# A change to a kernel

A Trainium2 kernel in raw Bass. Each change is traced through the code before it is run; then its result is given, and at the end why.

## The inputs

From the reference program:

~~~python
D_MODEL = 2048
BATCH = 1
SEQ = 512
DEPTH = 1
N_MIXERS = 2
NSA_HEADS = 16
NSA_GROUPS = 4
NSA_HEAD_DIM = 128
NSA_REP = NSA_HEADS // NSA_GROUPS
CMP_LEN = 32
CMP_STRIDE = 16
SEL_BLOCK = 64
N_SELECT = 16
WINDOW = 512
Q_BLOCK = 128
NSA_IN = NSA_HEADS * NSA_HEAD_DIM + 6 * NSA_GROUPS * NSA_HEAD_DIM + 3 * NSA_HEADS
ML_HEADS = 8
ML_V_DIM = D_MODEL // ML_HEADS
ML_QK_DIM = ML_V_DIM // 2
ML_CHUNK = 64
ML_IN = 2 * ML_HEADS * ML_QK_DIM + 2 * ML_HEADS * ML_V_DIM + 2 * ML_HEADS
D_FF = -(-8 * D_MODEL // (3 * 256)) * 256
EPS = 1e-6
NEG_INIT = -1e30
kernel_name = 'hybrid_nsa_mlstm_swiglu_trunk'
_drawn_inputs = setup_inputs
def setup_inputs(seed: int = 0) -> dict:
    key = jax.random.key(seed)
    ks = jax.random.split(key, 24)
    n_nsa = sum(1 for i in range(DEPTH) if i % N_MIXERS == 0)
    n_ml = sum(1 for i in range(DEPTH) if i % N_MIXERS == 1)
    dh = NSA_HEAD_DIM
    f32 = jnp.float32
    def nrm(k, shape, scale):
        return jax.random.normal(k, shape, f32) * scale
    f_bias = jnp.linspace(3.0, 6.0, ML_HEADS, dtype=f32)
    b_if = jnp.concatenate([nrm(ks[14], (n_ml, ML_HEADS), 0.1),
                            f_bias[None, :] + nrm(ks[15], (n_ml, ML_HEADS), 0.1)], axis=-1)
    return {
        'x': nrm(ks[0], (BATCH, SEQ, D_MODEL), 1.0),
        'norm_mix_g': 1.0 + nrm(ks[1], (DEPTH, D_MODEL), 0.02),
        'norm_ffn_g': 1.0 + nrm(ks[2], (DEPTH, D_MODEL), 0.02),
        'nsa_w_in': nrm(ks[3], (n_nsa, D_MODEL, NSA_IN), D_MODEL ** -0.5),
        'nsa_b_gate': nrm(ks[4], (n_nsa, 3 * NSA_HEADS), 0.1),
        'nsa_q_norm_g': 1.0 + nrm(ks[5], (n_nsa, dh), 0.02),
        'nsa_k_norm_g': 1.0 + nrm(ks[6], (n_nsa, 3, dh), 0.02),
        'nsa_cmp_pos': nrm(ks[7], (n_nsa, 2, CMP_LEN, dh), 0.1),
        'nsa_cmp_w1': nrm(ks[8], (n_nsa, 2, CMP_LEN * dh, dh), (CMP_LEN * dh) ** -0.5),
        'nsa_cmp_b1': nrm(ks[9], (n_nsa, 2, dh), 0.02),
        'nsa_cmp_w2': nrm(ks[10], (n_nsa, 2, dh, dh), dh ** -0.5),
        'nsa_w_out': nrm(ks[11], (n_nsa, NSA_HEADS * dh, D_MODEL), (NSA_HEADS * dh) ** -0.5),
        'ml_w_in': nrm(ks[12], (n_ml, D_MODEL, ML_IN), D_MODEL ** -0.5),
        'ml_b_if': b_if,
        'ml_out_norm_g': 1.0 + nrm(ks[13], (n_ml, ML_HEADS * ML_V_DIM), 0.02),
        'ml_w_out': nrm(ks[16], (n_ml, ML_HEADS * ML_V_DIM, D_MODEL), (ML_HEADS * ML_V_DIM) ** -0.5),
        'ffn_w_gate': nrm(ks[17], (DEPTH, D_MODEL, D_FF), D_MODEL ** -0.5),
        'ffn_w_up': nrm(ks[18], (DEPTH, D_MODEL, D_FF), D_MODEL ** -0.5),
        'ffn_w_down': nrm(ks[19], (DEPTH, D_FF, D_MODEL), D_FF ** -0.5),
    }
def setup_inputs(seed=0):
    import zlib
    import numpy as np
    out = dict(_drawn_inputs(seed))
    spreads = {}
    factors = {'norm_mix_g': 8.0,
     'norm_ffn_g': 3.832,
     'nsa_b_gate': 7.011,
     'nsa_q_norm_g': 8.0,
     'nsa_k_norm_g': 8.0,
     'nsa_cmp_b1': 8.0}
    for name, (base, spread) in spreads.items():
        noise = np.random.default_rng([zlib.crc32(name.encode()), seed]).standard_normal(out[name].shape)
        drawn = base * np.exp(spread * noise) if base else spread * noise
        out[name] = __import__('jax').numpy.asarray(drawn.astype(out[name].dtype))
    for name, factor in factors.items():
        out[name] = (out[name] * factor).astype(out[name].dtype)
    return out
~~~

## The kernel

This version passes the check below. Parts that the changes do not touch are left out, as marked.

~~~python
import concourse.bass as bass
from concourse import mybir
from contextlib import ExitStack
P = 128
S, D = 512, 2048
HEADS, GROUPS, DH = 16, 4, 128
REP = HEADS // GROUPS
CMP_LEN, CMP_STRIDE = 32, 16
N_CMP = (S - CMP_LEN) // CMP_STRIDE + 1
CPAD = 32
SEL_BLOCK, N_SELECT, WINDOW = 64, 16, 512
D_FF = 5632
EPS = 1e-6
MASKED = -2.0 ** 100
FLOOR = -2.0 ** 66
TT = S // P
KD = D // P
# ... lines 18 to 22 left out
RAW, RING = 2, 4
CMP_UNITS = 12
T0 = 2 * CMP_UNITS
P0, P_UNITS = T0 + 2, 16
A0 = P0 + GROUPS * P_UNITS
B0 = A0 + 24
F0, F_UNITS = B0 + 8, 24
# ... lines 30 to 43 stand in the diff
    ACT, ALU, AX = mybir.ActivationFunctionType, mybir.AluOpType, mybir.AxisListType
    NC4 = N_CMP * GROUPS
    ctx = ExitStack()
    with ctx:
        def sb(name, shape, dt=f32):
            return ctx.enter_context(nc.sbuf_tensor(name, shape, dt))
        def over(name, shape, at, dt=f32):
            return nc.alloc_sbuf_tensor_at(name, shape, dt, offset=at)
        def sem(name):
            return ctx.enter_context(nc.semaphore(name))
        hTh, hTl = sb("hTh", [P, KD, S], f32r), sb("hTl", [P, KD, S], f32r)
# ... lines 55 to 57 left out
        ot = x_rows[:, :, :].rearrange("p t d -> p (t d)").rearrange("p (h s) -> p h s", s=S)
        x2 = x_rows
        q_at = nc.sbuf_base
        qh, ql = sb("qh", [P, REP, S], f32r), sb("ql", [P, REP, S], f32r)
        kh, kl = sb("kh", [P, 2, S], f32r), sb("kl", [P, 2, S], f32r)
        vh, vl = sb("vh", [P, TT, 2 * DH], f32r), sb("vl", [P, TT, 2 * DH], f32r)
# ... lines 64 to 66 left out
        h_rows = over("h_rows", [P, 2, TT, 512], q_at)
        mTh, mTl = over("mTh", [P, 4, S], q_at + 16 * 1024, f32r), over("mTl", [P, 4, S], q_at + 24 * 1024, f32r)
        stage_at = nc.sbuf_base
        kst, vst = sb("kst", [P, 2, S]), sb("vst", [P, 2, S])
# ... lines 71 to 77 stand in the diff
        ident, ident16 = sb("ident", [P, P]), sb("ident16", [P, P], bf16)
        inv128 = sb("inv128", [P, P])
# ... lines 80 to 96 stand in the diff
        rqs, rqn = sb("rqs", [P, REP * TT]), sb("rqn", [P, REP * TT])
        krr = sb("krr", [P, 8])
        ss, rr = sb("ss", [P, 16]), sb("rr", [P, 4])
        cmx, csum = sb("cmx", [P, REP * TT]), sb("csum", [P, REP * TT])
        nmax, nb, sums, wgt = (sb(n, [P, 2]) for n in ("nmax", "nb", "sums", "wgt"))
        ps = ctx.enter_context(nc.psum_tensor("ps", [P, 8, S], f32))
        def bank(b):
            return ps[:, b, :]
# ... lines 105 to 107 left out
        x2_loaded = sem("x2_loaded")
        raw_loaded = [sem(f"raw_loaded{i}") for i in range(RAW)]
        hi_ready, lo_ready, units_used = sem("hi_ready"), sem("lo_ready"), sem("units_used")
# ... lines 111 to 121 left out
        vst_ready, ksq_ready, kst_ready, ksum_done = sem("vst_ready"), sem("ksq_ready"), sem("kst_ready"), sem("ksum_done")
        k_den, k_root, kdiag_ready, kb_done, k_norm = (sem(n) for n in ("k_den", "k_root", "kdiag_ready", "kb_done", "k_norm"))
        q_hi, q_lo, qsq_ready, qsum_done = sem("q_hi"), sem("q_lo"), sem("qsq_ready"), sem("qsum_done")
        q_den, rqn_ready, k_hi, k_lo, v_hi, v_lo = (sem(n) for n in ("q_den", "rqn_ready", "k_hi", "k_lo", "v_hi", "v_lo"))
        group_ready, cs_done, cs_ready, c_exp, pc_ready = (sem(n) for n in ("group_ready", "cs_done", "cs_ready", "c_exp", "pc_ready"))
        trc_done, ptc_ready = sem("trc_done"), sem("ptc_ready")
        s_done, nb_ready, exp_done, p_ready = sem("s_done"), sem("nb_ready"), sem("exp_done"), sem("p_ready")
        tr_done, pt_hi, pt_lo, pv_done, o_ready = (sem(n) for n in ("tr_done", "pt_hi", "pt_lo", "pv_done", "o_ready"))
        ot_hi, ot_lo, own_hi, own_lo = sem("ot_hi"), sem("ot_lo"), sem("own_hi"), sem("own_lo")
        x2a_added, x2b_added, x2_sq = sem("x2a_added"), sem("x2b_added"), sem("x2_sq")
# ... lines 132 to 138 left out
        w_up_v = w_up[0].rearrange("(q k p) c -> q p k c", k=4, p=P)
        w1_v = cmp_w1[0].rearrange("t (j l p) c -> t j p l c", l=8, p=P)
        w_out_v = w_out[0].rearrange("(q k p) c -> q p k c", k=4, p=P)
# ... lines 142 to 149 stand in the diff
            def done(self, ins):
                ins.then_inc(vector_done, 1)
                self.local += 1
            def settle(self):
                wait(self.eng, vector_done, self.base + self.local, self.per, self.i)
            def enter(self, i, per):
                self.base += self.local
                self.local, self.per, self.i = 0, per, i
            def leave(self, turns):
# ... lines 159 to 164 stand in the diff
            def unit(n, halves, per=0, i=0):
                if n >= RAW:
                    wait(sp, lo_ready, n - RAW + 1, per, i)
                for dst, src in halves:
                    sp.dma_start(dst, src).then_inc(raw_loaded[n % RAW], 16)
            def k_halves(n, src, k):
                dst = raw[:, n % RAW, :].rearrange("p (k c) -> p k c", k=k)
                return [(dst[:, a:a + k // 2, :], src[:, a:a + k // 2, :]) for a in (0, k // 2)]
            def column_halves(n, src_a, src_b):
                dst = raw[:, n % RAW, :].rearrange("p (k c) -> p k c", k=4)
# ... lines 175 to 229 left out
        def _(pool):
            pool.dma_start(rows[0:64, :], cmp_pos[0].rearrange("t l d -> (t l) d")).then_inc(rows_loaded, 16)
            pool.dma_start(rows[64:66, :], cmp_b1[0]).then_inc(rows_loaded, 16)
            pool.dma_start(rows[66:67, :], q_g).then_inc(rows_loaded, 16)
            pool.dma_start(rows[67:70, :], k_g[0]).then_inc(rows_loaded, 16)
            pool.memset(ident[:, :], 0.0).then_inc(zeroed, 1)
            pool.memset(causal[:, :], 0.0).then_inc(zeroed, 1)
            pool.memset(causal_cmp[:, :, :], 0.0).then_inc(zeroed, 1)
            pool.memset(inv128[:, :], 1.0 / P).then_inc(zeroed, 1)
            pool.memset(neg_half[:, :], -0.5).then_inc(zeroed, 1)
            pool.memset(kch[:, :, :].bitcast(f32), 0.0).then_inc(zeroed, 1)
            pool.memset(kcl[:, :, :].bitcast(f32), 0.0).then_inc(zeroed, 1)
# ... lines 242 to 247 left out
            pool.affine_select(out=causal_cmp[:, :, :], in_=causal_cmp[:, :, :], compare_op=ALU.is_ge,
                               fill=MASKED, base=-(CMP_LEN - 1), pattern=[[P, TT], [-CMP_STRIDE, CPAD]],
                               channel_multiplier=1).then_inc(consts_ready, 1)
            pool.dma_start(bgate[:, :], b_gate.to_broadcast([P, NG])).then_inc(bgate_loaded, 16)
            pool.dma_start(w2[:, :, :], cmp_w2[0].rearrange("t p d -> p t d")).then_inc(w2_loaded, 16)
            def inverse_root(ap, done):
                n, m = ap.shape
                pool.tensor_tensor(ap, ap, neg_half[0:n, 0:1].to_broadcast([n, m]), ALU.pow).then_inc(done, 1)
            for t in range(TT):
                pool.wait_ge(rms_den, t + 1)
                inverse_root(rr[:, t:t + 1], rms_root)
            pool.wait_ge(kc_den, 1)
            inverse_root(krr[0:NC4, 0:1], kc_root)
# ... lines 261 to 268 stand in the diff
            pool.wait_ge(ot_lo, OWN // 2)
            pool.dma_start(x2[:, :, :], x[0].rearrange("(t p) d -> p t d", p=P)).then_inc(x2_loaded, 16)
            pool.dma_start(gain_row[:, :], ffn_g.to_broadcast([P, D])).then_inc(gain2_loaded, 16)
# ... lines 272 to 274 left out
        def _(act):
            def copy(dst, src):
                return nc.scalar.activation(dst, src, ACT.Copy)
            def square(dst, src):
                return nc.scalar.activation(dst, src, ACT.Square)
            def split(n, per=0, i=0):
                wait(act, raw_loaded[n % RAW], 32 * (n // RAW + 1), 32 * per // RAW, i)
                if n >= RING:
                    wait(act, units_used, n - RING + 1, per, i)
                copy(wh[:, n % RING, :], raw[:, n % RAW, :]).then_inc(hi_ready, 1)
# ... lines 285 to 327 left out
            def values_out(per, i, p):
                wait(act, units_used, P0 + 4, per, i)
                for b in range(2):
                    copy(vst[:, b, :], bank(6 + b)).then_inc(vst_ready, 1)
            def keys_out(per, i, p):
                wait(act, units_used, P0 + 8, per, i)
                for b in range(2):
                    square(sq[:, b, :], bank(6 + b)).then_inc(ksq_ready, 1)
            def queries_out(per, i, p, h0):
                wait(act, units_used, P0 + 12 + 2 * h0, per, i)
                if h0 == 0:
                    wait(act, kb_done, 2, 2, p)
                else:
                    wait(act, qsum_done, 1, 2, p)
                for h in (h0, h0 + 1):
                    copy(qh[:, h, :], bank(6 + h - h0)).then_inc(q_hi, 1)
                    square(sq[:, h - h0, :], bank(6 + h - h0)).then_inc(qsq_ready, 1)
            def keys_split(p):
                wait(act, k_norm, 2, 2, p)
                copy(kh[:, :, :], kst[:, :, :]).then_inc(k_hi, 1)
            def values_split(p):
                wait(act, vst_ready, 2, 2, p)
                copy(vh[:, :, :].rearrange("p t c -> p (t c)"), vst[:, :, :].rearrange("p a s -> p (a s)"))\
                    .then_inc(v_hi, 1)
            for u in range(P_UNITS):
# ... lines 353 to 356 left out
                if u == 11:
                    queries_out(0, 0, 0, 0)
                if u == 15:
                    queries_out(0, 0, 0, 2)
                split(P0 + u + RING)
# ... lines 362 to 408 stand in the diff
                        if j == K_AT:
# ... lines 410 to 425 stand in the diff
                    copy(hTh[:, 4 * c + kk, :], bank(kk + 4 * (c == 3))).then_inc(h2T_hi, 1)
            for c in range(4):
                split(B0 + 2 * c + RING)
                split(B0 + 2 * c + 1 + RING)
# ... lines 430 to 438 left out
            def slab(s, last):
                for j in range(F_UNITS):
# ... lines 441 to 445 left out
                    if j in (7, 15):
                        for c in range(2):
                            wait(act, m_ready, (j - 7) // 4 + c + 1, 4, s)
                            copy(mTh[:, (j - 7) // 4 + c, :], ffn_work[:, 2 + c, :]).then_inc(m_hi, 1)
# ... lines 450 to 455 left out
        def _(dve):
            own = Own(dve)
            def lo(dst, src, hi, done):
                nc.vector.tensor_tensor(dst, src, hi.bitcast(f32), ALU.subtract).then_inc(done, 1)
            def split(n, per=0, i=0):
                wait(dve, hi_ready, n + 1, per, i)
                lo(wl[:, n % RING, :], raw[:, n % RAW, :], wh[:, n % RING, :], lo_ready)
# ... lines 463 to 560 left out
            def keys_norm(p, b):
                wait(dve, kst_ready, 2, 2, p)
                wait(dve, kb_done, b + 1, 2, p)
                nc.vector.tensor_tensor(kst[:, b, :], kst[:, b, :], bank(0), ALU.mult).then_inc(k_norm, 1)
            def queries_out(p, h0):
                for h in (h0, h0 + 1):
                    wait(dve, qsq_ready, h + 1, 4, p)
                    lo(ql[:, h, :], bank(6 + h - h0), qh[:, h, :], q_lo)
            def queries_den(p, h0):
                wait(dve, qsum_done, h0 // 2 + 1, 2, p)
                at = slice(h0 * TT, (h0 + 2) * TT)
                nc.vector.tensor_scalar(rqn[:, at], bank(0)[:, at], EPS, float(DH), ALU.add, ALU.mult)\
                    .then_inc(q_den, 1)
# ... lines 574 to 576 left out
            def values_split(p):
                wait(dve, v_hi, 1, 1, p)
                lo(vl[:, :, :].rearrange("p t c -> p (t c)"), vst[:, :, :].rearrange("p a s -> p (a s)"),
                   vh[:, :, :].rearrange("p t c -> p (t c)"), v_lo)
            for u in range(P_UNITS):
# ... lines 582 to 592 left out
                if u == 13:
                    queries_den(0, 0)
                if u == 15:
                    queries_out(0, 2)
# ... lines 597 to 632 stand in the diff
                    wait(dve, c_exp, 1, 1, g)
                    own.done(nc.vector.reduce_sum(csum[:, :], pc[:, :, :], axis=AX.X))
                    own.settle()
                    own.done(nc.vector.tensor_scalar_max(csum[:, :], csum[:, :], 1e-30))
# ... lines 637 to 640 left out
                    own.done(nc.vector.tensor_tensor(csum[:, :].rearrange("p (h t) -> p h t", h=REP),
                                                     csum[:, :].rearrange("p (h t) -> p h t", h=REP),
                                                     gate3[:, :, :, 0], ALU.mult))
# ... lines 644 to 657 stand in the diff
                    own.settle()
# ... lines 659 to 672 stand in the diff
                    if i <= STEPS:
                        weigh(i - 1)
                    if i == 1:
                        compressed_weigh()
                    if i % 8 == 1 and i < STEPS:
                        wait(dve, trc_done, i // 8 + 1, REP, g)
# ... lines 679 to 704 stand in the diff
                        keys_den(g + 1)
                    if j == KSUM_AT:
                        keys_diag(g + 1)
                    if j == KB_AT - 1:
                        keys_norm(g + 1, 0)
                    if j == KB2_AT - 1:
                        keys_norm(g + 1, 1)
                    if j == Q_AT:
# ... lines 713 to 730 stand in the diff
                    dve.wait_ge(units_used, B0 + u + 1)
                    for b in range(2):
                        at = x2[:, 2 * b:2 * b + 2, u * 256:(u + 1) * 256]
                        nc.vector.tensor_tensor(at, at, bank(4 + 2 * half + b).rearrange("p (t c) -> p t c", t=2),
                                                ALU.add).then_inc(x2b_added, 1)
# ... lines 736 to 741 left out
                nc.vector.tensor_tensor(h_rows[:, c % 2, :, :], x2[:, :, c * 512:(c + 1) * 512],
                                        gain_row[:, c * 512:(c + 1) * 512].rearrange("p (a d) -> p a d", a=1)
                                        .to_broadcast([P, TT, 512]), ALU.mult).then_inc(h2_ready, 1)
# ... lines 745 to 755 left out
            nc.vector.tensor_scalar(rr[:, :], rr[:, :], P ** -2.0, None, ALU.mult).then_inc(r2_den, 1)
# ... lines 757 to 799 left out
        def _(pe):
            def mm(out_, a, b, start=False, stop=False):
                return nc.tensor.matmul(out_, a, b, start=start, stop=stop, skip_group_check=True)
            def mm3(out_, a, b, start, stop):
                mm(out_, a[0], b[0], start=start)
                mm(out_, a[0], b[1])
                return mm(out_, a[1], b[0], stop=stop)
# ... lines 807 to 843 left out
            for ty in range(2):
                for j in range(CMP_UNITS):
# ... lines 846 to 850 left out
                    else:
# ... lines 852 to 856 left out
                        for ll in range(8):
                            l = 8 * (j - 8) + ll
                            o, e = l % CMP_STRIDE, l // CMP_STRIDE
                            at = slice(ll * P, (ll + 1) * P)
# ... lines 861 to 864 left out
                        last.then_inc(units_used, 1)
# ... lines 866 to 870 left out
                    if n == CMP_UNITS + 2:
                        pe.wait_ge(kc_sq, 1)
                        mm(bank(7)[0:NC4, 0:1], sq[:, 0, 0:NC4], inv128[:, 0:1], True, True).then_inc(kcsum_done, 1)
                    if n == CMP_UNITS + 6:
                        pe.wait_ge(kc_diag, 1)
                        mm(bank(7)[:, 0:NC4], inv128[0:NC4, :], sq[0:NC4, 0, 0:NC4], True, True).then_inc(kcb_done, 1)
            for q in range(2):
                n = T0 + q
                arrive(n)
                for kk in range(8):
                    k, at = 8 * q + kk, slice(kk * P, (kk + 1) * P)
                    last = mm3(bank(5), (wh[:, n % RING, at], wl[:, n % RING, at]), (hTh[:, k, :], hTl[:, k, :]),
                               k == 0, k == KD - 1)
                last.then_inc(units_used, 1)
            pe.wait_ge(gelu_done, 2)
            pe.wait_ge(kc_raw, 1)
            for grp in range(GROUPS):
                last = mm(bank(6)[0:N_CMP, grp * DH:(grp + 1) * DH], hdn[:, 1, :, grp], w2[:, 1, :], True, True)
            last.then_inc(vc_done, 1)
            def proj_half(u, half, per, i, p):
# ... lines 891 to 902 stand in the diff
                    columns_half(n, u % 4, half, 6 + half)
            def keys_sums(p):
                wait(pe, ksq_ready, 2, 2, p)
# ... lines 906 to 915 left out
            def queries_sums(p, h0):
                wait(pe, qsq_ready, h0 + 2, 4, p)
                if h0:
                    wait(pe, q_den, 1, 2, p)
                for h in (h0, h0 + 1):
                    for t in range(TT):
                        last = mm(bank(0)[:, h * TT + t:h * TT + t + 1], sq[:, h - h0, t * P:(t + 1) * P],
                                  inv128[:, 0:1], True, True)
                last.then_inc(qsum_done, 1)
            for u in range(P_UNITS):
# ... lines 926 to 938 left out
                    keys_bcast(0, 0)
                if u == 10:
                    keys_bcast(0, 1)
# ... lines 942 to 983 stand in the diff
                    c, q = u // 3, u % 3
                    if half == 0:
                        arrive(A0 + u)
                        if c == 0:
                            pe.wait_ge(ot_lo, 2 * q + 2)
                    if q == 0 and c:
# ... lines 990 to 999 stand in the diff
                        h = i // 8
                        wait(pe, pc_ready, 1, 1, g)
                        if h:
                            wait(pe, ptc_ready, h, REP, g)
# ... lines 1004 to 1011 left out
                    wait(pe, p_ready, i + 1, STEPS, g)
                    if i >= 2:
                        wait(pe, pt_lo, i - 1, STEPS, g)
                    for k in range(t + 1):
                        ks = slice(k * P, (k + 1) * P)
                        last = nc.tensor.transpose(bank(4 + i % 2)[:, ks], pbuf[:, i % 2, ks], ident[:, :])
# ... lines 1018 to 1046 stand in the diff
                    pe.wait_ge(h2T_lo, 4 * c)
                if c == 3:
                    pe.wait_ge(x2b_added, 16)
                for kk in range(4):
# ... lines 1051 to 1054 left out
            pe.wait_ge(own_lo, REP)
            pe.wait_ge(x2a_added, 16)
            for c in range(8):
# ... lines 1058 to 1060 left out
                for half in range(2):
                    bk = 4 + 2 * (c % 2) + half
                    for tt in range(2):
                        for kk in range(4):
                            k, at = OWN + kk, slice(kk * 256, (kk + 1) * 256)
                            ts = slice((2 * half + tt) * P, (2 * half + tt + 1) * P)
# ... lines 1067 to 1069 left out
                last.then_inc(units_used, 1)
# ... lines 1071 to 1081 left out
            def slab(s):
                for j in range(F_UNITS):
# ... lines 1084 to 1103 left out
                    for t in range(TT):
                        for kk in range(2):
                            k, at, ts = 2 * q + kk, slice(kk * 512, (kk + 1) * 512), slice(t * P, (t + 1) * P)
                            last = mm3(bank(4 * (c % 2) + t), (mTh[:, k, ts], mTl[:, k, ts]),
                                       (wh[:, n % RING, at], wl[:, n % RING, at]), k == 0, k == 3)
                    last.then_inc(units_used, 1)
# ... lines 1110 to 1116 stand in the diff
def kernel(**inputs):
    import numpy as _np
    import concourse.bacc as _bacc
# ... lines 1120 to 1134 left out
~~~

## The check

Each version is built for the chip and then run in the instruction-level simulator with its race detector on. The run must end, and the outputs must be finite and agree with the reference within bounds. A version can fail by a data race, a semaphore race, a deadlock, NaN or inf, wrong values, a read of memory that it has not written, or a refusal by the build. The simulator fills memory that was never written with NaN and refuses most reads of bytes that still belong to an earlier tile.

## Change 1, to the kernel above

~~~diff
--- before.py
+++ after.py
@@ -30,14 +30,22 @@
 SLABS = D_FF // 512
 LAST = GROUPS - 1
 OWN = LAST * REP
-STEPS = REP * TT * 2
-FILL_P = [[0, 1, 2], [3, 4], [5], [6], [7], []] + [[u] for u in range(8, 16)] + [[]] \
-    + [[u] for u in range(16, 24)] + [[]] + [[24, 25], [26, 27], [28], [29], [30], [31], [], []]
-FILL_A = [[] if i % 4 == 3 else [2 * (3 * (i // 4) + i % 4), 2 * (3 * (i // 4) + i % 4) + 1] for i in range(STEPS)]
-V_AT, K_AT, Q_AT, Q2_AT = (FILL_P.index(next(f for f in FILL_P if u in f)) for u in (7, 15, 23, 31))
-KSUM_AT, KB_AT, KB2_AT, QSUM_AT, QSUM2_AT = 15, 18, 20, 26, 31
+STEPS = REP * 2 * TT
+HEAD_FILL = [0, 1, 2, 3]
+FILL_P = [[4], [5], [6], [7], [8], [], [9], [10], [11], [], [12], [13], [14], [15], [], [16], [17], [],
+          [18], [19], [20], [21], [22], [23], [], [24], [25], [26], [27], [28], [29], [30]]
+TAIL_P = [31]
+FILL_A = [[], [], [], []] * 8
+TAIL_A = [47]
+_next = 4
+for _i in range(STEPS):
+    _n = 0 if _i % TT == 1 else 1 if _i in (6, 7, 22, 23, 31) else 2
+    FILL_A[_i] = list(range(_next, _next + _n))
+    _next += _n
+V_AT, K_AT, Q_AT = (next(i for i, f in enumerate(FILL_P) if u in f) for u in (7, 15, 23))
+KSUM_AT, KB_AT, KB2_AT, QSUM_AT, KSPLIT_AT = K_AT + 2, K_AT + 5, K_AT + 7, Q_AT + 3, STEPS - 2
 assert S // SEL_BLOCK <= N_SELECT and WINDOW >= S
-assert len(FILL_P) == len(FILL_A) == STEPS
+assert _next == TAIL_A[0] and len(FILL_P) == STEPS
 def nsa_swiglu_block(nc, x, mix_g, ffn_g, w_in, b_gate, q_g, k_g, cmp_pos, cmp_w1, cmp_b1, cmp_w2,
                      w_out, w_gate, w_up, w_down, out):
     f32, f32r, bf16 = mybir.dt.float32, mybir.dt.float32r, mybir.dt.bfloat16
@@ -71,7 +79,12 @@
         gain_row = over("gain_row", [P, D], stage_at)
         ffn_work = over("ffn_work", [P, 4, S], stage_at)
         pbuf = sb("pbuf", [P, 2, S])
-        pth, ptl = sb("pth", [P, 2, S], f32r), sb("ptl", [P, 2, S], f32r)
+        PT_AT = [0, 3, 6, 4]
+        pt_at = nc.sbuf_base
+        pth, ptl = sb("pth", [P, 10, P], f32r), sb("ptl", [P, 10, P], f32r)
+        w2 = over("w2", [P, 2, DH], pt_at)
+        hdn = over("hdn", [P, 2, N_CMP, GROUPS], pt_at + 1024)
+        rows = over("rows", [P, P], pt_at + 2048)
         sq = sb("sq", [P, 2, S])
         diag = sq[:, :, :].rearrange("p a s -> p (a s)").rearrange("p (j c) -> p j c", c=P)
         rbc = over("rbc", [P, S], nc.sbuf_base - 4 * S)
@@ -80,17 +93,14 @@
         neg_half = sb("neg_half", [P, 1])
         causal = sb("causal", [P, P], bf16)
         causal_cmp = sb("causal_cmp", [P, TT, CPAD], bf16)
-        rows = sb("rows", [P, P])
         cols = sb("cols", [P, 72])
         gains = sb("gains", [P, 3])
         bgate = sb("bgate", [P, NG])
         gates = sb("gates", [P, TT, NG])
         gates_g = sb("gates_g", [P, TT, 3 * REP])
-        w2 = sb("w2", [P, 2, DH])
         hb = sb("hb", [P, 2])
-        hdn = sb("hdn", [P, 2, N_CMP, GROUPS])
         kch, kcl = sb("kch", [P, GROUPS, CPAD], f32r), sb("kcl", [P, GROUPS, CPAD], f32r)
-        kcgh, kcgl = sb("kcgh", [P, CPAD], f32r), sb("kcgl", [P, CPAD], f32r)
+        kcg = sb("kcg", [P, 2, CPAD], f32r)
         vc, vcg = sb("vc", [CPAD, GROUPS, DH]), sb("vcg", [CPAD, DH])
         pc = sb("pc", [P, REP * TT, CPAD])
         ptc = sb("ptc", [CPAD, S])
@@ -142,8 +152,8 @@
         w_down_v = w_down[0].rearrange("(q k p) c -> p q k c", k=2, p=P)
         def wait(eng, s, base, per=0, i=0):
             eng.wait_ge(s, i * per + base if per else base)
-        def ended(fill, i):
-            return [u // 2 for u in fill[i] if u % 2]
+        def ended(halves):
+            return [u // 2 for u in halves if u % 2]
         class Own:
             def __init__(self, eng):
                 self.eng, self.base, self.local, self.per, self.i = eng, 0, 0, 0, 0
@@ -159,6 +169,12 @@
                 assert self.local == self.per, (self.local, self.per)
                 self.base += turns * self.per
                 self.local, self.per, self.i = 0, 0, 0
+        def pt_tiles(i, pt):
+            t, bk = i % TT, bank(4 + i % 2)
+            if t < TT - 1:
+                return [(pt[:, t:t + 3 * t + 1:3, :], bk[:, 0:(t + 1) * P].rearrange("p (k c) -> p k c", c=P))]
+            return [(pt[:, t:t + 7:3, :], bk[:, 0:t * P].rearrange("p (k c) -> p k c", c=P)),
+                    (pt[:, PT_AT[t] + t, :], bk[:, t * P:(t + 1) * P])]
         block = ctx.enter_context(nc.Block())
         @block.sync
         def _(sp):
@@ -261,8 +277,9 @@
             def group_roots(p):
                 wait(pool, k_den, 1, 1, p)
                 inverse_root(krr[:, :], k_root)
-                wait(pool, q_den, 2, 2, p)
-                inverse_root(rqn[:, :], rqn_ready)
+                for b in range(2):
+                    wait(pool, q_den, b + 1, 2, p)
+                    inverse_root(rqn[:, b * 2 * TT:(b + 1) * 2 * TT], rqn_ready)
             group_roots(0)
             with pool.Fori(0, LAST) as g:
                 group_roots(g + 1)
@@ -362,47 +379,57 @@
                 if u == 12:
                     keys_split(0)
             values_split(0)
-            def attention(g, fill, last):
+            def attention(g, fill, tail, last):
                 def compressed_exp():
                     wait(act, cs_ready, 1, 1, g)
                     nc.scalar.activation(pc[:, :, :], pc[:, :, :], ACT.Exp).then_inc(c_exp, 1)
                 def probs(i):
-                    nk = (i // 2 % TT + 1) * P
+                    t, m = i % TT, i // (2 * TT) * TT + i % TT
+                    nk = (t + 1) * P
                     wait(act, nb_ready, i + 1, STEPS, g)
                     nc.scalar.activation(pbuf[:, i % 2, 0:nk], bank(2 + i % 2)[:, 0:nk], ACT.Exp,
-                                         bias=nb[:, i % 2:i % 2 + 1], scale=rqs[:, i // 2:i // 2 + 1],
+                                         bias=nb[:, i % 2:i % 2 + 1], scale=rqs[:, m:m + 1],
                                          accum_out=sums[:, i % 2:i % 2 + 1]).then_inc(exp_done, 1)
                 def pt_part(i):
-                    nk = (i // 2 % TT + 1) * P
                     wait(act, tr_done, i + 1, STEPS, g)
-                    if i >= 2:
-                        wait(act, pv_done, i - 1, STEPS, g)
-                    copy(pth[:, i % 2, 0:nk], bank(4 + i % 2)[:, 0:nk]).then_inc(pt_hi, 1)
+                    if i >= TT and i % TT == 0:
+                        wait(act, pv_done, i // TT, 2 * REP, g)
+                    for dst, src in pt_tiles(i, pth):
+                        last = copy(dst, src)
+                    last.then_inc(pt_hi, 1)
                 def head_out(h):
-                    wait(act, pv_done, 2 * TT * (h + 1), STEPS, g)
+                    wait(act, pv_done, 2 * (h + 1), 2 * REP, g)
                     if last:
                         copy(hTh[:, OWN + h, :], bank(1)).then_inc(own_hi, 1)
                     else:
                         copy(ot[:, bass.ds(g * REP + h, 1), :].rearrange("p a b -> p (a b)"), bank(1))\
                             .then_inc(o_ready, 1)
-                if last:
-                    act.wait_ge(o_ready, OWN)
-                    for q in range(OWN // 2):
-                        copy(hTh[:, 2 * q:2 * q + 2, :], ot[:, 2 * q:2 * q + 2, :]).then_inc(ot_hi, 1)
-                probs(0)
-                compressed_exp()
-                for i in range(1, STEPS + 1):
-                    if i < STEPS:
-                        probs(i)
-                    pt_part(i - 1)
-                    if i > 8 and i % 8 == 1:
-                        head_out(i // 8 - 1)
-                    j = i - 1
-                    for u in ended(fill, j):
+                def first_out(q):
+                    copy(hTh[:, 2 * q:2 * q + 2, :], ot[:, 2 * q:2 * q + 2, :]).then_inc(ot_hi, 1)
+                def splits(units):
+                    for u in units:
                         if last:
                             split(A0 + u + RING)
                         else:
                             split(P0 + P_UNITS + u + RING, P_UNITS, g)
+                if last:
+                    act.wait_ge(o_ready, OWN)
+                    first_out(0)
+                    first_out(1)
+                probs(0)
+                compressed_exp()
+                if last:
+                    for q in range(2, OWN // 2):
+                        first_out(q)
+                splits(ended(HEAD_FILL))
+                for i in range(1, STEPS + 1):
+                    if i < STEPS:
+                        probs(i)
+                    j = i - 1
+                    pt_part(j)
+                    if j >= 8 and j % 8 == 0:
+                        head_out(j // 8 - 1)
+                    splits(ended(fill[j]))
                     if not last:
                         if j == V_AT:
                             values_out(P_UNITS, g + 1, g + 1)
@@ -410,16 +437,18 @@
                             keys_out(P_UNITS, g + 1, g + 1)
                         if j == Q_AT:
                             queries_out(P_UNITS, g + 1, g + 1, 0)
-                        if j == Q2_AT:
+                        if j == KSPLIT_AT:
                             wait(act, s_done, STEPS, STEPS, g)
-                            queries_out(P_UNITS, g + 1, g + 1, 2)
                             keys_split(g + 1)
+                if not last:
+                    queries_out(P_UNITS, g + 1, g + 1, 2)
                 head_out(REP - 1)
+                splits(ended(tail))
                 if not last:
                     values_split(g + 1)
             with act.Fori(0, LAST) as g:
-                attention(g, FILL_P, False)
-            attention(LAST, FILL_A, True)
+                attention(g, FILL_P, TAIL_P, False)
+            attention(LAST, FILL_A, TAIL_A, True)
             def hidden_part(c):
                 for kk in range(4):
                     act.wait_ge(h2T_banks, 4 * c + kk + 1)
@@ -597,36 +626,59 @@
                 split(P0 + u + RING)
                 if u == 12:
                     keys_split(0)
-            queries_den(0, 2)
-            values_split(0)
             dve.wait_ge(vc_ready, 1)
             dve.wait_ge(kc_lo, 1)
             dve.wait_ge(gates_ready, 1)
-            def attention(g, fill, last):
-                wait(dve, rqn_ready, 1, 1, g)
-                own.done(nc.vector.tensor_copy(rqs[:, :], rqn[:, :]))
-                own.done(nc.vector.tensor_copy(kcgh[:, :], kch[:, bass.ds(g, 1), :].bitcast(f32)
+            def attention(g, fill, tail, last):
+                own.done(nc.vector.tensor_copy(kcg[:, 0, :], kch[:, bass.ds(g, 1), :].bitcast(f32)
                                                .rearrange("p a c -> p (a c)")))
-                own.done(nc.vector.tensor_copy(kcgl[:, :], kcl[:, bass.ds(g, 1), :].bitcast(f32)
+                own.done(nc.vector.tensor_copy(kcg[:, 1, :], kcl[:, bass.ds(g, 1), :].bitcast(f32)
                                                .rearrange("p a c -> p (a c)")))
                 own.done(nc.vector.tensor_copy(gates_g[:, :, :], gates[:, :, bass.ds(g * (3 * REP), 3 * REP)]))
                 nc.vector.tensor_copy(vcg[:, :], vc[:, bass.ds(g, 1), :].rearrange("p a d -> p (a d)"))\
                     .then_inc(group_ready, 1)
+                queries_den(g, 2)
+                values_split(g)
+                def first_out(q):
+                    dve.wait_ge(ot_hi, q + 1)
+                    lo(hTl[:, 2 * q:2 * q + 2, :], ot[:, 2 * q:2 * q + 2, :], hTh[:, 2 * q:2 * q + 2, :], ot_lo)
+                def splits(units):
+                    for u in units:
+                        if last and u % 3 == 2:
+                            if u == 2:
+                                dve.wait_ge(x2_loaded, 16)
+                            dve.wait_ge(units_used, A0 + u + 1)
+                            for b in range(2):
+                                at = x2[:, 2 * b:2 * b + 2, u // 3 * 256:(u // 3 + 1) * 256]
+                                nc.vector.tensor_tensor(at, at, bank(6 + b).rearrange("p (t c) -> p t c", t=2),
+                                                        ALU.add).then_inc(x2a_added, 1)
+                        if last:
+                            split(A0 + u + RING)
+                        else:
+                            split(P0 + P_UNITS + u + RING, P_UNITS, g)
+                if last:
+                    first_out(0)
+                    first_out(1)
+                wait(dve, rqn_ready, 2, 2, g)
+                own.done(nc.vector.tensor_copy(rqs[:, :], rqn[:, :]))
                 own.settle()
-                if last:
-                    for q in range(OWN // 2):
-                        dve.wait_ge(ot_hi, q + 1)
-                        lo(hTl[:, 2 * q:2 * q + 2, :], ot[:, 2 * q:2 * q + 2, :], hTh[:, 2 * q:2 * q + 2, :], ot_lo)
                 def each(ap):
                     return ap.rearrange("p (i a) -> p i a", a=1).to_broadcast([P, REP * TT, CPAD])
                 def compressed_scores():
-                    sc = bank(0).rearrange("p (i c) -> p i c", c=CPAD)
+                    sc = ps[:, 0:2, :].rearrange("p b (i n c) -> p (b i) n c", n=2, c=CPAD)
                     wait(dve, cs_done, 1, 1, g)
-                    own.done(nc.vector.reduce_max(cmx[:, :], sc, axis=AX.X))
+                    for h in range(REP):
+                        at = slice(h * TT, (h + 1) * TT)
+                        last_ = nc.vector.tensor_tensor(pc[:, at, :], sc[:, at, 1, :], causal_cmp[:, :, :], ALU.add)
+                    own.done(last_)
+                    own.settle()
+                    own.done(nc.vector.tensor_tensor(pc[:, :, :], pc[:, :, :], sc[:, :, 0, :], ALU.add))
+                    own.settle()
+                    own.done(nc.vector.reduce_max(cmx[:, :], pc[:, :, :], axis=AX.X))
                     own.settle()
                     own.done(nc.vector.tensor_scalar_max(cmx[:, :], cmx[:, :], FLOOR))
                     own.settle()
-                    own.done(nc.vector.tensor_tensor(pc[:, :, :], sc, each(cmx[:, :]), ALU.subtract))
+                    own.done(nc.vector.tensor_tensor(pc[:, :, :], pc[:, :, :], each(cmx[:, :]), ALU.subtract))
                     own.settle()
                     nc.vector.tensor_tensor(pc[:, :, :], pc[:, :, :], each(rqs[:, :]), ALU.mult).then_inc(cs_ready, 1)
                 def compressed_weigh():
@@ -644,14 +696,14 @@
                     own.settle()
                     nc.vector.tensor_tensor(pc[:, :, :], pc[:, :, :], each(csum[:, :]), ALU.mult).then_inc(pc_ready, 1)
                 def maximum(i):
-                    nk = (i // 2 % TT + 1) * P
-                    e, m = slice(i % 2, i % 2 + 1), i // 2
+                    nk = (i % TT + 1) * P
+                    e, m = slice(i % 2, i % 2 + 1), i // (2 * TT) * TT + i % TT
                     wait(dve, s_done, i + 1, STEPS, g)
                     own.done(nc.vector.tensor_reduce(nmax[:, e], bank(2 + i % 2)[:, 0:nk], AX.X, ALU.max, negate=True))
                     own.settle()
                     nc.vector.tensor_scalar(nb[:, e], nmax[:, e], rqs[:, m:m + 1], None, ALU.mult).then_inc(nb_ready, 1)
                 def weigh(i):
-                    h, t, b = i // 8, i // 2 % TT, i % 2
+                    h, b, t = i // (2 * TT), i // TT % 2, i % TT
                     nk, e = (t + 1) * P, slice(i % 2, i % 2 + 1)
                     wait(dve, exp_done, i + 1, STEPS, g)
                     own.done(nc.vector.tensor_scalar_max(wgt[:, e], sums[:, e], 1e-30))
@@ -659,14 +711,19 @@
                     own.done(nc.vector.reciprocal(wgt[:, e], wgt[:, e]))
                     own.settle()
                     gate = gates_g[:, t, 3 * h + 1 + b:3 * h + 2 + b]
-                    nc.vector.tensor_scalar(pbuf[:, b, 0:nk], pbuf[:, b, 0:nk], wgt[:, e], gate, ALU.mult, ALU.mult)\
+                    nc.vector.tensor_scalar(pbuf[:, i % 2, 0:nk], pbuf[:, i % 2, 0:nk], wgt[:, e], gate, ALU.mult, ALU.mult)\
                         .then_inc(p_ready, 1)
                 def pt_part(i):
-                    nk = (i // 2 % TT + 1) * P
                     wait(dve, pt_hi, i + 1, STEPS, g)
-                    lo(ptl[:, i % 2, 0:nk], bank(4 + i % 2)[:, 0:nk], pth[:, i % 2, 0:nk], pt_lo)
+                    for (dst, src), (hi, _) in zip(pt_tiles(i, ptl), pt_tiles(i, pth)):
+                        last_ = nc.vector.tensor_tensor(dst, src, hi.bitcast(f32), ALU.subtract)
+                    last_.then_inc(pt_lo, 1)
                 maximum(0)
                 compressed_scores()
+                if last:
+                    for q in range(2, OWN // 2):
+                        first_out(q)
+                splits(ended(HEAD_FILL))
                 for i in range(1, STEPS + 2):
                     if i < STEPS:
                         maximum(i)
@@ -679,26 +736,14 @@
                         nc.vector.tensor_copy(ptc[:, :], bank(0)[0:CPAD, :]).then_inc(ptc_ready, 1)
                     if i < 2:
                         continue
-                    pt_part(i - 2)
                     j = i - 2
+                    pt_part(j)
+                    if last and j >= 8 and j % 8 == 0:
+                        dve.wait_ge(own_hi, j // 8)
+                        lo(hTl[:, OWN + j // 8 - 1, :], bank(1), hTh[:, OWN + j // 8 - 1, :], own_lo)
+                    splits(ended(fill[j]))
                     if last:
-                        if j >= 8 and j % 8 == 0 or j == STEPS - 1:
-                            h = (j + 7) // 8 - 1
-                            dve.wait_ge(own_hi, h + 1)
-                            lo(hTl[:, OWN + h, :], bank(1), hTh[:, OWN + h, :], own_lo)
-                        for u in ended(fill, j):
-                            if u % 3 == 2:
-                                if u == 2:
-                                    dve.wait_ge(x2_loaded, 16)
-                                dve.wait_ge(units_used, A0 + u + 1)
-                                for b in range(2):
-                                    at = x2[:, 2 * b:2 * b + 2, u // 3 * 256:(u // 3 + 1) * 256]
-                                    nc.vector.tensor_tensor(at, at, bank(6 + b).rearrange("p (t c) -> p t c", t=2),
-                                                            ALU.add).then_inc(x2a_added, 1)
-                            split(A0 + u + RING)
                         continue
-                    for u in ended(fill, j):
-                        split(P0 + P_UNITS + u + RING, P_UNITS, g)
                     if j == K_AT:
                         keys_out(g + 1)
                     if j == KSUM_AT - 1:
@@ -713,18 +758,19 @@
                         queries_out(g + 1, 0)
                     if j == QSUM_AT - 1:
                         queries_den(g + 1, 0)
-                    if j == Q2_AT:
-                        queries_out(g + 1, 2)
-                    if j == Q2_AT + 1:
+                    if j == KSPLIT_AT:
                         keys_split(g + 1)
-                    if j == STEPS - 1:
-                        queries_den(g + 1, 2)
-                        values_split(g + 1)
+                if last:
+                    dve.wait_ge(own_hi, REP)
+                    lo(hTl[:, OWN + REP - 1, :], bank(1), hTh[:, OWN + REP - 1, :], own_lo)
+                else:
+                    queries_out(g + 1, 2)
+                splits(ended(tail))
             with dve.Fori(0, LAST) as g:
                 own.enter(g, DVE_GROUP)
-                attention(g, FILL_P, False)
+                attention(g, FILL_P, TAIL_P, False)
                 own.leave(LAST)
-            attention(LAST, FILL_A, True)
+            attention(LAST, FILL_A, TAIL_A, True)
             for c in range(4):
                 for half in range(2):
                     u = 2 * c + half
@@ -891,12 +937,12 @@
                 n = P0 + u
                 if half == 0:
                     arrive(n, per, i)
-                    if u == 4:
-                        wait(pe, vst_ready, 2, 2, p)
-                    if u == 8:
-                        wait(pe, kst_ready, 2, 2, p)
-                    if u == 12:
-                        wait(pe, q_lo, 2, 4, p)
+                if u == 4:
+                    wait(pe, vst_ready, half + 1, 2, p)
+                if u == 8:
+                    wait(pe, kst_ready, half + 1, 2, p)
+                if u == 12:
+                    wait(pe, q_lo, half + 1, 4, p)
                 if u < 4:
                     tokens_half(n, u % 4, half, 6 + half)
                 else:
@@ -942,42 +988,47 @@
                 if u == 12:
                     wait(pe, k_norm, 2)
                     queries_sums(0, 0)
-            queries_sums(0, 2)
-            def attention(g, fill, last_group):
-                wait(pe, q_lo, 4, 4, g)
-                wait(pe, group_ready, 1, 1, g)
-                for i in range(REP * TT):
-                    h, t = i // TT, i % TT
-                    ts, at = slice(t * P, (t + 1) * P), bank(0)[:, i * CPAD:(i + 1) * CPAD]
-                    mm3(at, (qh[:, h, ts], ql[:, h, ts]), (kcgh[:, :], kcgl[:, :]), True, False)
-                    last = mm(at, ident16[:, :], causal_cmp[:, t, :], stop=True)
-                last.then_inc(cs_done, 1)
+            def attention(g, fill, tail, last_group):
+                def compressed_scores():
+                    wait(pe, group_ready, 1, 1, g)
+                    wait(pe, q_den, 2, 2, g)
+                    wait(pe, v_hi, 1, 1, g)
+                    for i in range(REP * TT):
+                        h, t = i // TT, i % TT
+                        ts, at = slice(t * P, (t + 1) * P), i % 8 * 2 * CPAD
+                        mm(bank(i // 8)[:, at:at + 2 * CPAD], qh[:, h, ts], kcg[:, :, :].rearrange("p n c -> p (n c)"),
+                           start=True)
+                        last = mm(bank(i // 8)[:, at:at + CPAD], ql[:, h, ts], kcg[:, 0, :], stop=True)
+                    last.then_inc(cs_done, 1)
                 def scores(i):
-                    h, t, b = i // 8, i // 2 % TT, i % 2
+                    h, b, t = i // (2 * TT), i // TT % 2, i % TT
                     ts, nk, bk = slice(t * P, (t + 1) * P), (t + 1) * P, bank(2 + i % 2)
                     if i >= 2:
                         wait(pe, exp_done, i - 1, STEPS, g)
                     mm3(bk[:, 0:nk], (qh[:, h, ts], ql[:, h, ts]), (kh[:, b, 0:nk], kl[:, b, 0:nk]), True, False)
                     mm(bk[:, t * P:nk], ident16[:, :], causal[:, :], stop=True).then_inc(s_done, 1)
-                def values(i):
-                    h, t, b = i // 8, i // 2 % TT, i % 2
-                    if i == 0:
+                def values(m):
+                    h, b = m // 2, m % 2
+                    if m == 0:
                         wait(pe, v_lo, 1, 1, g)
-                    if i % 8 == 0:
+                    if b == 0:
                         wait(pe, ptc_ready, h + 1, REP, g)
                         if h and last_group:
                             pe.wait_ge(own_lo, h)
                         elif h:
                             wait(pe, o_ready, h, REP, g)
                         mm(bank(1), vcg[:, :], ptc[:, :], start=True)
-                    wait(pe, pt_lo, i + 1, STEPS, g)
-                    for k in range(t + 1):
-                        ks, vs = slice(k * P, (k + 1) * P), slice(b * DH, (b + 1) * DH)
-                        last = mm3(bank(1)[:, t * P:(t + 1) * P], (vh[:, k, vs], vl[:, k, vs]),
-                                   (pth[:, i % 2, ks], ptl[:, i % 2, ks]), False, b == 1 and k == t)
+                    wait(pe, pt_lo, TT * (m + 1), STEPS, g)
+                    for k in range(TT):
+                        vs, at = slice(b * DH, (b + 1) * DH), slice(PT_AT[k] + k, PT_AT[k] + TT)
+                        last = mm3(bank(1)[:, k * P:], (vh[:, k, vs], vl[:, k, vs]),
+                                   (pth[:, at, :].rearrange("p t c -> p (t c)"), ptl[:, at, :].rearrange("p t c -> p (t c)")),
+                                   False, b == 1 and k == TT - 1)
                     last.then_inc(pv_done, 1)
                 def filler(w):
                     u, half = w // 2, w % 2
+                    if u == 0:
+                        wait(pe, q_lo, 3 + half, 4, g)
                     if not last_group:
                         proj_half(u, half, P_UNITS, g + 1, g + 1)
                         return
@@ -990,10 +1041,21 @@
                         pe.wait_ge(x2a_added, 2 * (c - 1) + half + 1)
                     tokens_half(A0 + u, q, half, 6 + half, 12)
                 wait(pe, k_lo, 1, 1, g)
+                wait(pe, q_lo, 2, 4, g)
                 scores(0)
                 scores(1)
+                if not last_group:
+                    filler(HEAD_FILL[0])
+                queries_sums(g, 2)
+                if not last_group:
+                    filler(HEAD_FILL[1])
+                compressed_scores()
+                for w in HEAD_FILL[0 if last_group else 2:]:
+                    filler(w)
                 for i in range(STEPS):
-                    t, nk = i // 2 % TT, (i // 2 % TT + 1) * P
+                    t = i % TT
+                    if i > TT and t == 1:
+                        values(i // TT - 1)
                     for w in fill[i]:
                         filler(w)
                     if i % 8 == 0:
@@ -1018,29 +1080,25 @@
                     last.then_inc(tr_done, 1)
                     if i + 2 < STEPS:
                         scores(i + 2)
-                    if i:
-                        values(i - 1)
                     if last_group:
                         continue
                     if i == KSUM_AT:
-                        wait(pe, ptc_ready, 2, REP, g)
+                        wait(pe, ptc_ready, KSUM_AT // 8 + 1, REP, g)
                         keys_sums(g + 1)
                     if i == KB_AT:
-                        wait(pe, ptc_ready, 3, REP, g)
+                        wait(pe, ptc_ready, KB_AT // 8 + 1, REP, g)
                         keys_bcast(g + 1, 0)
                     if i == KB2_AT:
                         keys_bcast(g + 1, 1)
                     if i == QSUM_AT:
-                        wait(pe, ptc_ready, 4, REP, g)
+                        wait(pe, ptc_ready, QSUM_AT // 8 + 1, REP, g)
                         queries_sums(g + 1, 0)
-                    if i == QSUM2_AT:
-                        queries_sums(g + 1, 2)
-                values(STEPS - 1)
-                if not last_group:
-                    wait(pe, o_ready, REP, REP, g)
+                for w in tail:
+                    filler(w)
+                values(2 * REP - 1)
             with pe.Fori(0, LAST) as g:
-                attention(g, FILL_P, False)
-            attention(LAST, FILL_A, True)
+                attention(g, FILL_P, TAIL_P, False)
+            attention(LAST, FILL_A, TAIL_A, True)
             def hidden_tiles(c):
                 pe.wait_ge(h2_ready, c + 1)
                 if 0 < c < 3:
@@ -1110,7 +1168,7 @@
             with pe.Fori(0, SLABS - 1) as s:
                 slab(s)
             slab(SLABS - 1)
-DVE_GROUP = 4 + 3 + 4 + 3 * STEPS
+DVE_GROUP = 4 + 5 + 4 + 3 * STEPS
 _INS = ['x', 'norm_mix_g', 'norm_ffn_g', 'nsa_w_in', 'nsa_b_gate', 'nsa_q_norm_g', 'nsa_k_norm_g', 'nsa_cmp_pos',
         'nsa_cmp_w1', 'nsa_cmp_b1', 'nsa_cmp_w2', 'nsa_w_out', 'ffn_w_gate', 'ffn_w_up', 'ffn_w_down']
 _OUTS = [((1, 512, 2048), 'float32')]
~~~

### Trace

**1. Hunks in order.**
- Constants: head-major, branch, tile step order. New HEAD_FILL, FILL_P, TAIL_P, FILL_A, TAIL_A and `*_AT` values.
- SBUF: `pth`/`ptl` become 10 slots of 128. `w2`, `hdn`, `rows` overlay `pth`. `kcg` joins `kcgh`/`kcgl`.
- `ended` takes a list; `pt_tiles` is new.
- Pool: two `rqn` halves, two `rqn_ready`.
- ACT: `pv_done` now 8 per group, `first_out` split up, the second `queries_out` after the loop.
- DVE: `queries_den(g,2)` and `values_split(g)` move to the group's start; compressed scores read banks 0 and 1; `causal_cmp` is read by DVE.
- PE: waits per half, compressed scores in banks 0 and 1, `values(m)` per head and branch, the `o_ready` wait at group end removed.
- DVE_GROUP 109.

**2. Fill tables.** STEPS = 32. FILL_P has 32 entries; half 7 is at 3, 15 at 13, 23 at 23, 30 at 31. So V_AT=3, K_AT=13, Q_AT=23, KSUM=15, KB=18, KB2=20, QSUM=26, KSPLIT=30. FILL_A gives [4,5] at 0, none at 1, [12] at 6, [13] at 7, [34] at 22, [35] at 23, [46] at 31; `_next` ends at 47, so `assert _next == TAIL_A[0]` holds.

**3. Slots of `pth`.** Row k uses `PT_AT[k]+k .. PT_AT[k]+3`: 0-3, 4-6, 8-9, 7, which are disjoint. `pt_tiles` writes t=0: {0}; t=1: {1,4}; t=2: {2,5,8}; t=3: {3,6,9} plus 7. These are the same (k,t) cells. The matmul widths 512, 384, 256, 128 match `bank(1)[:, k*P:]`. Values agree.

**4. Overlays.** Does `pth` overwrite something live? `w2` takes bytes 0-1023, `hdn` 1024-2015, `rows` 2048-2559, all inside `pth`'s 5120. The first `pth` write waits `tr_done` 1, which PE raises after the `vc_done` matmuls. The Trainium skill's tensor page says matmuls complete in program order, so PE's reads are over. Space falls: +2048 against −2528 bytes.

**5. Reuse of `pth`/`ptl`.** `pt_part(4)` waits `pv_done` 1 from `values(0)`, issued at PE i=5 before its transposes. `values(0)` needs `pt_lo` 4, which DVE gives at its i=5 (j=3). ACT has already run `probs(5)` when it blocks. Middle: `pt_part(16)` waits `pv_done` 4, `values(3)` at i=17, with `pt_lo` 16 from j=15. Last: `values(6)` at i=29, `values(7)` after the loop. Across groups, `head_out(REP-1)` waits `pv_done` 8 before ACT's next `pt_part(0)`, and DVE follows `pt_hi`. No cycle and no overlap.

**6. Bank 1 without the `o_ready` wait.** Can group g+1's compressed scores hit bank 1 while ACT reads head 3? PE now has `wait(pe, v_hi, 1, 1, g)`. ACT issues `values_split(g+1)` after `head_out(REP - 1)`, and its queue is strict FIFO, so that increment follows the read. `values(0)` starts bank 1 only after `ptc_ready` 1, behind DVE's reads of banks 0 and 1.

**7. Compressed arithmetic.** Each start matmul writes 64 columns, qh·kch and qh·kcl, then ql·kch adds to the first 32 directly after. The next start clears the bank's bits but not its data, as the PSUM page of the Trainium skill states. The view merges b (512) and i (64×8) evenly. Each DVE add has one PSUM input. `causal_cmp`'s writer is Pool, ahead of its `rqn_ready`; DVE waits `rqn_ready` 2 first. The intermediate adds are settled, the four-head add by its last instruction on a FIFO engine.

**8. Counters.** DVE own: kcg twice, gates_g and rqs make 4; compressed 5; weigh 4, with the reciprocal presumably in left-out lines 637-640; 32 + 64. The sum 109 equals DVE_GROUP. `rqn_ready` 2, `q_den` 2 and `pv_done` 8 per group match their `per`.

**9. Heads 2 and 3 of q.** Does PE read `ql[:,2:4]` early? It waits only `q_lo` 2 before `scores(0)`, which reads head 0. Compressed scores wait `group_ready`, a DVE instruction after `queries_out(g+1, 2)`. In the last group this precedes the fillers. ACT overwrites `qh[:,2:4]` after `pt_part(31)`, so after every score. Heads 0 and 1 are overwritten at j=23, after `tr_done` 24; scores below i=16 are past.

**10. Bank 0.** `queries_sums(g,2)` waits `q_den` 1; `q_den` 2 precedes compressed writes. KSUM, KB, KB2 and QSUM are 15, 18, 20, 26, and `//8+1` gives 2, 3, 3, 4. Between `keys_sums` at i=15 and the transposes at i=16, the ordering against `keys_den` would be in lines 1004-1011, left out; the old indices were equal, so the change does not move this place.

**11. Banks 6 and 7.** `u == 4` waits `vst_ready` half+1, raised after that bank's copy. `u == 12` waits `q_lo` half+1, which follows `qsq_ready` of the same head. `u == 0` waits `q_lo` 3+half. `u == 8` waits `kst_ready` half+1; whether DVE's `keys_out` follows ACT's square per bank is left out (lines 463-560).

**12. Deadlock at group ends.** PE runs `filler(31)` before `values(7)`, so `units_used` P0+16 arrives; ACT's `queries_out(…,2)` also needs `qsum_done` 1 from i=26. DVE's `queries_out` then runs, ACT's `head_out` gets `pv_done` 8, and tail splits follow. Next group: PE's `queries_sums(g,2)` precedes what DVE's `queries_den(g,2)` needs. Pool takes `q_den` 1 and 2 in that order. At i=25 PE waits `q_lo` 1; DVE reaches j=23 with `s_done` 26, given at i=23.

**13. Last group.** HEAD unit 1 needs `ot_lo` 4, and unit 2 at i=0 needs 6; DVE gives them after its compressed scores, which PE issued before the fillers. At i=2, unit 3 waits `x2a_added` 1 from unit 2 at DVE j=0, needing PE i=0 and `exp_done` 2. At i=11, unit 9 waits on unit 8 at j=10; DVE i=12 needs `s_done` 13, given at i=10. `gain_row` overlays `kst`/`vst`, but its DMA waits `ot_lo` 6, after DVE's `values_split`. Unit 23 ends in the tail and `x2a_added` reaches 16.

**14. Operands.** The step-3 slices stay inside 10 slots; `bitcast(f32)` keeps the size. The build's handling of a step whose range is not a multiple (0:1:3) is not shown, a small risk.

**15. Weighing.** No fault was found on the printed lines. The riskiest new access is the compressed scores into bank 1 with the group-end wait gone, closed by `wait(pe, v_hi, 1, 1, g)` behind ACT's `head_out`. What remains is the per-half `kst_ready` wait and lines 1004-1011. The forecast is a pass.

Verdict before the run: it passes the check (chance of passing: 80 in 100).

### Result

The version deadlocked.

~~~text
DeadlockException: Deadlock detected!
simulate(): machine quiescent with 53 timeline(s) still parked — deadlock:
  core 0 I-1670: parked on SemWait { wait: SyncWait { sync_type: semaphore, id: 182, ant_name: Some("tr_done"), wait_mode: sem_ge_imm, wait_value: Some(121), wait_reg: None }, receive_overhead_ns: 4 }
  core 0 I-3614: parked on SemWait { wait: SyncWait { sync_type: semaphore, id: 176, ant_name: Some("trc_done"), wait_mode: sem_ge_imm, wait_value: Some(16), wait_reg: None }, receive_overhead_ns: 7 }
  core 0 I-484: parked on SemWait { wait: SyncWait { sync_type: semaphore, id: 113, ant_name: Some("lo_ready"), wait_mode: sem_ge_imm, wait_value: Some(112), wait_reg: None }, receive_overhead_ns: 0 }
[cut]
~~~

## Trying a fix

The message, cut after three of 53 timelines, shows the last group: ACT's `pt_part(24)` wants `tr_done` 96+25, DVE at i=25 wants `trc_done` 12+4, and SP's unit 113 wants `lo_ready` 112. The new `_i in (6, 7, 22, 23, 31)` puts half 35 at 23 and half 36 at 24. PE at i=24 runs half 36 first, waiting `x2a_added` 11. Unit 17's add supplies it, at DVE's j=23, i=25, behind the `trc_done` wait that PE meets only after this filler: a cycle. A repair must end unit 17 by step 22. Singles at 23 and 24 give 34, 35 at 22, 36 at 23, 37 at 24. Units 3, 6, 9, 12, 15 and 21 wait on no such iteration.

~~~diff
--- before.py
+++ after.py
@@ -40,5 +40,5 @@
 _next = 4
 for _i in range(STEPS):
-    _n = 0 if _i % TT == 1 else 1 if _i in (6, 7, 22, 23, 31) else 2
+    _n = 0 if _i % TT == 1 else 1 if _i in (6, 7, 23, 24, 31) else 2
     FILL_A[_i] = list(range(_next, _next + _n))
     _next += _n
~~~

Unit 17's add now falls at DVE's j=22, i=24, which has no `trc_done` wait and needs `s_done` 25 and `tr_done` 23 of the group, both given at PE's i=22. Half 36 can then run at i=23, and the transposes of i=24 follow. Five singles remain, so `_next` still ends at 47; steps from 26 on are unchanged. The risk is a fault after step 24 or in left-out lines, which the deadlock hid; a pass is likely. Chance of passing: 85 in 100.

The patched version passed the check.

The run passes, which bears out the cycle: half 36, ahead of step 24's transposes, waited for an add that stood behind DVE's `trc_done` wait. No chip run was made. The patch cures the cycle by moving half 35 from step 23 to 22 and half 36 from step 24 to 23; half 37 stays at 24. "A repair must end unit 17 by step 22" is too strong: starting unit 18 after step 24's transposes would also break the cycle. The place where PE raises `trc_done` is guessed from left-out lines 1004 to 1011.

## Why change 1 failed

The rule is that an engine's queue runs in program order, so a filler ahead of the transposes may wait only for what the other engine gives before it needs them. The code's semaphores alone decide it; a chip would hang too. In the old kernel unit 17 stood at step 22, with step 23 empty, so its add came in DVE's i = 24, which has no `trc_done` wait.

The trace in hindsight. Step 13 went wrong. It tried unit 3 at i = 2 and "At i=11, unit 9 waits on unit 8 at j=10; DVE i=12 needs s_done 13", and did not try the later units. Only `s_done` and `exp_done` were followed on DVE; the `trc_done` wait, which stands in the same turn before the splits when `i % 8 == 1`, was left out.

The printed table gives every q = 0 unit that has the `x2a_added` wait: 3 at i = 2, 6 at 6, 9 at 11, 12 at 15, 15 at 19, 18 at 24, 21 at 28. Only unit 18 falls on a multiple of 8. Step 2 listed steps 22 and 23 but did not join them to the wait. In the patched version unit 18 starts at 23.

Step 12 omitted the same `trc_done` wait at j = 23, harmlessly: half 24 is at i = 25, after the transposes of i = 24. Step 15's pass rested on step 13.

To carry over. When a change re-tables filler work between steps, follow each filler that waits on another engine through every wait that stands ahead of the awaited increment on that engine, periodic ones such as every eighth step included, for all such fillers and not only a few.
